# A change to a kernel

A Trainium2 kernel in Tile. Each change is traced through the code before it is run; then its result is given, and at the end why.

## The inputs

From the reference program:

~~~python
D_MODEL = 2048
BATCH = 1
SEQ = 512
DEPTH = 1
DEC_BATCH = 1
DEC_SEQ = 64
PAST_LEN = 128
CHUNK = 64
N_META = 16
Q_BLOCK = 128
EPS = 1e-6
N_DIFF_HEADS = 8
DIFF_HEAD_DIM = 64
DIFF_V_DIM = 2 * DIFF_HEAD_DIM
D_DIFF_QK = N_DIFF_HEADS * 2 * DIFF_HEAD_DIM
D_DIFF = N_DIFF_HEADS * DIFF_V_DIM
DIFF_SCALE = DIFF_HEAD_DIM ** -0.5
N_MLA_HEADS = 8
MLA_NOPE_DIM = 128
MLA_ROPE_DIM = 64
MLA_V_DIM = 128
MLA_Q_LORA = 512
MLA_KV_LORA = 256
D_MLA = N_MLA_HEADS * MLA_V_DIM
MLA_SCALE = (MLA_NOPE_DIM + MLA_ROPE_DIM) ** -0.5
ROPE_THETA = 10000.0
D_MIX = D_DIFF + D_MLA
D_IN = 2 * D_DIFF_QK + D_DIFF + MLA_Q_LORA + MLA_KV_LORA + MLA_ROPE_DIM
OFF_K = D_DIFF_QK
OFF_V = 2 * D_DIFF_QK
OFF_CQ = OFF_V + D_DIFF
OFF_CKV = OFF_CQ + MLA_Q_LORA
OFF_KR = OFF_CKV + MLA_KV_LORA
REL_BUCKETS = 32
REL_MAX_DIST = 128
D_FF = ((8 * D_MODEL // 3 + 255) // 256) * 256
kernel_name = 'hymba_diff_mla_streaming_encoder_step'
~~~

The reference program's inputs, by name, type and shape:

~~~text
x_prompt: float32 [1, 512, 2048]
x_sample: float32 [1, 64, 2048]
cache_diff_k: float32 [1, 1, 128, 8, 2, 64]
cache_diff_v: float32 [1, 1, 128, 8, 128]
cache_mla_ckv: float32 [1, 1, 128, 256]
cache_mla_krope: float32 [1, 1, 128, 64]
meta_tokens: float32 [16, 2048]
rel_bias: float32 [32, 8]
norm_attn_g: float32 [1, 2048]
w_in: float32 [1, 2048, 3904]
diff_lambda: float32 [1, 4, 64]
diff_subln_g: float32 [1, 128]
mla_q_norm_g: float32 [1, 512]
mla_w_uq: float32 [1, 512, 1536]
mla_kv_norm_g: float32 [1, 256]
mla_w_ukv: float32 [1, 256, 2048]
w_out: float32 [1, 2048, 2048]
norm_ffn_g: float32 [1, 2048]
ffn_w_gate: float32 [1, 2048, 5632]
ffn_w_up: float32 [1, 2048, 5632]
ffn_w_down: float32 [1, 5632, 2048]
final_norm_g: float32 [2048]
~~~

## The kernel

This version passes the check below. Parts that the changes do not touch are left out, as marked.

~~~python
import itertools
import math
from contextlib import ExitStack
import numpy as np
import concourse.bass as bass
import concourse.tile as tile
from concourse import mybir
from concourse._compat import with_exitstack
F32 = mybir.dt.float32
F32R = mybir.dt.float32r
AF = mybir.ActivationFunctionType
ALU = mybir.AluOpType
# ... lines 13 to 15 left out
P = 128
D = 2048
KC = D // P
SEQ, NM, NS, PAST = 512, 16, 64, 128
# ... lines 20 to 22 left out
TH = T // 2
TP = T + PAST
QH = TQ // 2
TPH = TP // 2
H = 8
DH = 64
# ... lines 29 to 35 left out
NREL = 656
OFF_K, OFF_V, OFF_CQ, OFF_CKV, OFF_KR = 1024, 2048, 3072, 3584, 3840
WR_BUFS, WH_BUFS, Z_BUFS, OT_BUFS = 2, 2, 3, 4
HELD = 2
class Streams:
    def __init__(self):
        self.now = 0.0
        self.live = []
        self.slots = {}
    def bank(self, name, bufs):
        self.slots[name] = [0.0] * bufs
    def take(self, name):
        free = self.slots[name]
        while not free or free[0] > self.now:
            yield max(free[0] - self.now, 0.01) if free else 0.1
        free.pop(0)
    def give(self, name, delay):
        self.slots[name].append(self.now + delay)
        self.slots[name].sort()
    def spawn(self, rank, gen, after=()):
        e = dict(rank=rank, gen=gen, ready=self.now, after=list(after), done=False)
        self.live.append(e)
# ... lines 58 to 76 left out
class OrderedTensorEngine:
    def __init__(self, tc, streams):
        self.tc, self.streams, self.pe = tc, streams, tc.nc.tensor
    def matmul(self, out, lhsT, rhs, start, stop):
        n = int(np.prod(rhs.shape[1:]))
        self.streams.now += max(n, 256) * (0.00042 if rhs.dtype == F32R else 0.00168)
        self.tc.keep_in_program_order(self.pe.matmul(out, lhsT, rhs, start=start, stop=stop))
# ... lines 84 to 96 left out
def encoder_step(
    ctx: ExitStack,
    tc: tile.TileContext,
    x_prompt, x_sample, cache_k, cache_v, cache_ckv, cache_kr, meta, rel_bias,
    g_attn, w_in, lam_p, g_sub, g_q, w_uq, g_kv, w_ukv, w_out, g_ffn, w_gate, w_up, w_down, g_fin,
    c_onehot, c_cos, c_sin, c_rot, c_ident, c_kmask, c_qmask,
    y_prompt, y_sample, nk_p, nv_p, nckv_p, nkr_p, nk_s, nv_s, nckv_s, nkr_s,
):
    nc = tc.nc
    V, S, Q, G = Engine(tc, nc.vector), Engine(tc, nc.scalar), Engine(tc, nc.sync), nc.gpsimd
    st = Streams()
    PE = OrderedTensorEngine(tc, st)
    cp = ctx.enter_context(tc.tile_pool(name="cp", bufs=1))
# ... lines 110 to 125 stand in the diff
        V.tensor_tensor(lo, src, f32(hi), op=ALU.subtract)
    def split(hi, lo, src):
        S.activation(hi, src, AF.Copy)
        sub_lo(lo, src, hi)
    def split_scaled(hi, lo, src, g):
        S.activation(hi, src, AF.Copy, scale=g)
        V.scalar_tensor_tensor(lo, src, g, f32(hi), op0=ALU.mult, op1=ALU.subtract)
    def rsqrt(r, v):
        S.activation(r, v, AF.Ln)
        S.activation(r, r, AF.Exp, scale=-0.5)
        V.tensor_tensor(v, v, r, op=ALU.mult)
        V.scalar_tensor_tensor(v, v, -0.5, r, op0=ALU.mult, op1=ALU.mult)
        V.scalar_tensor_tensor(r, v, 1.5, r, op0=ALU.add, op1=ALU.mult)
    def weights(src, kcs, cols, pool=None):
        pool = pool or wp
        wr = pool.tile([P, kcs, cols], F32, name="wr", tag="wr", bufs=WR_BUFS)
        load(wr, src)
        wh = pool.tile([P, kcs, cols], F32R, name="wh", tag="wh", bufs=WH_BUFS)
        wl = pool.tile([P, kcs, cols], F32R, name="wl", tag="wl", bufs=WH_BUFS)
        split(wh, wl, wr)
        return wh, wl
    def mm3(outs, wh, wl, xh, xl, start, stop):
        n = len(outs)
        for p, (w, x) in enumerate(((wh, xh), (wh, xl), (wl, xh))):
            for i in range(n):
                PE.matmul(outs[i], w, x[i], start=start and p == 0, stop=stop and p == 2)
    def halves(ap):
        n = ap.shape[1] // 2
        return [ap[:, 0:n], ap[:, n:2 * n]]
    def project(ps, wsrc, xs):
        n = xs[0][0].shape[1] // 2
        for hf in range(2):
            wh, wl = weights(
                wsrc[hf * 8 * P:(hf + 1) * 8 * P, :].rearrange("(k p) c -> p k c", p=P), 8, P)
            for k in range(8):
                kc = hf * 8 + k
                mm3([ps[:, 0, 0:n], ps[:, 1, 0:n]], wh[:, k, :], wl[:, k, :],
                    halves(xs[kc][0]), halves(xs[kc][1]), kc == 0, kc == KC - 1)
                yield 0
    def project_stacked(ps, wsrc, xs):
        n = xs[0][0].shape[1] // 2
        for hf in range(2):
            wr = wp.tile([P, 8, P], F32, name="wr", tag="wr", bufs=WR_BUFS)[:, :, 0:DH]
            load(wr, wsrc[hf * 8 * P:(hf + 1) * 8 * P, :].rearrange("(k p) c -> p k c", p=P))
            w = wp.tile([P, 8, P], F32R, name="wh", tag="wh", bufs=WH_BUFS)
            split(w[:, :, 0:DH], w[:, :, DH:P], wr)
            for k in range(8):
                kc = hf * 8 + k
                for j, x in enumerate(xs[kc]):
                    for i, xi in enumerate(halves(x)):
                        PE.matmul(ps[:, i, 0:n], w[:, k, :], xi, start=kc + j == 0, stop=kc + j == KC)
                yield 0
    def probabilities_times_values(pt_b, p5, vkeys, vpast, pool, tbanks, pso, pace, done):
        def evac(name, src, rows, cols):
            hi = pool.tile([P, cols], F32R, name=name + "h", tag="pkh", bufs=3)
            lo = pool.tile([P, cols], F32R, name=name + "l", tag="pkl", bufs=3)
            split(hi[0:rows], lo[0:rows], src[0:rows, 0:cols])
            return hi, lo
        def times_values(n, p, c0):
            rows = p[0].shape[0]
            vh, vl = (v[0:rows] for v in vkeys[n])
            ph, pl = p
            for m, (a, b) in enumerate(((vh, ph), (vh, pl), (vl, ph))):
                PE.matmul(po[:, c0:c0 + ph.shape[1]], a, b, start=(n == 0 and m == 0), stop=(n == 3 and m == 2))
        def cut(pair, rows, c0, c1):
            return tuple(t[0:rows, c0:c1] for t in pair)
        yield from st.take("po")
        po = pso.tile([P, 512], F32, name="po", tag="po")
        last = []
        for g, blocks in enumerate((((0, 0), (0, 1), (0, 2), (0, 3)), ((1, 0), (1, 1), (1, 2), (1, 3)),
# ... lines 196 to 198 left out
            bank, tbank = tbanks[g % len(tbanks)]
            yield from st.take(bank)
            tp = tbank()
            for n, (t, b) in enumerate(blocks):
                PE.transpose(tp[:, n * P:(n + 1) * P], pt_b[b][:, t * P:(t + 1) * P], ident)
            w = len(blocks) * P
            if g == 3:
                PE.transpose(tp[:, w:w + NS], p5[:, OWN:OWN + P], ident[0:NS, 0:NS])
                PE.transpose(tp[0:OWN, w + NS:w + 2 * NS], p5[:, 0:OWN], ident[0:NS, 0:NS])
                w += NS
            pair = evac(f"pk{g}", tp, P, w)
            if g == 3:
                own = [pool.tile([P, NS], F32R, name="p5" + x) for x in "hl"]
                split(own[0][0:OWN], own[1][0:OWN], tp[0:OWN, w:w + NS])
# ... lines 213 to 220 left out
            st.give(bank, 1.9)
# ... lines 222 to 224 left out
        done(po, 0, SEQ)
        st.give("po", 1.2)
        yield pace
        yield from st.take("po")
        po5 = pso.tile([P, 512], F32, name="po", tag="po")
        n = 0
        for (vh, vl), (ph, pl) in ((vpast, cut(pair, P, 256, 256 + NS)),
                                   ([v[0:OWN] for v in vkeys[4]], cut(own, OWN, 0, NS))):
            for a, b in ((vh, ph), (vh, pl), (vl, ph)):
                PE.matmul(po5[:, 0:NS], a, b, start=(n == 0), stop=(n == 5))
                n += 1
        done(po5[:, 0:NS], SEQ, TQ)
        st.give("po", 1.0)
    def scores(b, sp, passes):
# ... lines 239 to 244 left out
        for bank, w, k0 in pieces:
            for i, (q, k) in enumerate(passes):
                PE.matmul(sp[0:n, bank, 0:w], q[:, q0:q0 + n], k[:, k0:k0 + w],
                          start=i == 0, stop=i == len(passes) - 1)
        if flat:
            return n, W, sp[0:n, 0, 0:W], lambda t: t
        return n, W, sp[0:n, :, 0:W // 2], lambda t: t.rearrange("p (a b) -> p a b", a=2)
    def ev(ps, n=TH):
# ... lines 253 to 256 left out
    def sum_squares(bank, tiles, tile_of):
        n = tiles[0].shape[1]
        total = None
        for z in tiles:
# ... lines 261 to 263 left out
            if total is None:
# ... lines 265 to 268 left out
        yield from st.take(bank)
        pq = PSUMS[bank]()
        for i in range(2):
            PE.matmul(pq[:, i, 0:n // 2], ones, total[:, i * (n // 2):(i + 1) * (n // 2)], start=True, stop=True)
        return pq
    xspill = dp.tile([KC, P, TQ], F32, name="xspill")
    x1spill = dp.tile([KC, P, TQ], F32, name="x1spill")
    x2spill = dp.tile([KC, P, TQ], F32, name="x2spill")
# ... lines 277 to 279 left out
    mspill = [dp.tile([P, TQ], F32, name=f"mspill{h}") for h in range(KC)]
    kmask = dp.tile([P, TP], F32, name="kmask")
    qmask = dp.tile([P, TQ], F32, name="qmask")
    trow = dp.tile([H, NREL], F32, name="trow")
    tsk = dp.tile([H, P, NREL], F32, name="tsk")
    def skewed(h, first, rows, cols):
        return bass.AP(tsk.tensor, tsk.offset + h * P * NREL + first, [[NREL - 1, rows], [1, cols]])
    with ExitStack() as ph:
        xp = ph.enter_context(tc.tile_pool(name="xp", bufs=1))
        az = ph.enter_context(tc.tile_pool(name="az", bufs=1))
        pj = ph.enter_context(tc.tile_pool(name="pj", bufs=2, space=PSUM))
        pss = ph.enter_context(tc.tile_pool(name="pss", bufs=1, space=PSUM))
        pst = ph.enter_context(tc.tile_pool(name="pst", bufs=1, space=PSUM))
        pso = ph.enter_context(tc.tile_pool(name="pso", bufs=1, space=PSUM))
        def pjt():
            return pj.tile([P, 2, 512], F32, name="ps", tag="ps")
        def sbig(name="sp"):
            return pss.tile([P, 2, 512], F32, name=name, tag="sp")
        PSUMS.update(ps=pjt, sp=sbig)
        def tbank(name="tp"):
            return pst.tile([P, 512], F32, name=name, tag="tp")
# ... lines 301 to 304 left out
        LATE = ((9, "h"), (13, "h"), (13, "l"), (15, "h"), (15, "l"), (12, "h"), (12, "l"), (14, "h"), (14, "l"),
                (11, "l"), (9, "l"), (11, "h"), (10, "h"), (10, "l"), (8, "h"), (8, "l"))
        x = {}
        for k, w in [(k, "h") for k in range(7)] + list(LATE) + [(k, "l") for k in range(7)] + [(7, "h"), (7, "l")]:
            x[k, w] = x_room(k, w, f"x{w}{k}")
        xh, xl = [[x[k, w] for k in range(KC)] for w in "hl"]
        xs1 = list(zip(xh, xl))
        xsq = [(a[:, NM:T], b[:, NM:T]) for a, b in xs1]
        rb = az.tile([P, T], F32, name="rb", tag="rb")
        lamv = az.tile([P, 2], F32, name="lamv")
        ones = cp.tile([P, P], F32, name="ones")
        V.memset(ones, 1.0)
        tok = [(P * j, P) for j in range(4)] + [(SEQ, OWN)]
        ptr = pjt()
        psq, psk, psv = pjt(), pjt(), None
        for e in (V, S, Q):
            e.ordered = True
        with tc.tile_pool(name="xn", bufs=1) as xn, tc.tile_pool(name="xc", bufs=1, side="right") as xc:
            gains = xn.tile([P, P], F32, name="gains")
            V.memset(gains, 0.0)
# ... lines 325 to 344 stand in the diff
                    elif j == 4:
                        load(t[0:NM, :], x_prompt[SEQ - NM:SEQ, cs])
# ... lines 347 to 353 stand in the diff
                    both = sbig("pxt").rearrange("p a b -> p (a b)")
                    parts = [(both[:, 0:T], slice(0, T))]
                    outs = [both[:, o:o + n] for o, n in tok]
                else:
                    main, rest = tbank("pxa"), pso.tile([P, 512], F32, name="pxb", tag="po")
                    parts = [(main, slice(0, SEQ)), (rest[:, 0:OWN], slice(SEQ, T))]
                    outs = [main[:, o:o + n] for o, n in tok[:4]] + [rest[:, 0:OWN]]
                for j, (o, n) in enumerate(tok):
                    PE.transpose(outs[j], xt_in[cg, j][0:n, k * P:(k + 1) * P], ident[0:n, 0:n])
                xt = xn.tile([P, T], F32, name="xt", tag="xt", bufs=7)
                g = gA[:, kc:kc + 1]
                for src, c in parts:
                    split_scaled(xh[kc][:, c], xl[kc][:, c], src, g)
                    V.tensor_copy(xt[:, c], src)
                store(xspill[kc], xt[:, NM:T])
            def squares(cg, js):
                for j in js:
                    n = tok[j][1]
                    S.activation(junk[0:n], xt_in[cg, j][0:n], AF.Square, accum_out=ssp[0:n, j, cg:cg + 1])
            def raw_weights(pool, r0, c0):
                wr = pool.tile([P, 8, P], F32, name="wr", tag="wr", bufs=WR_BUFS)
                load(wr, w_in[r0:r0 + 8 * P, c0:c0 + P].rearrange("(k p) c -> p k c", p=P))
                return wr
            def split_raw(pool, wr):
                wh = pool.tile([P, 8, P], F32R, name="wh", tag="wh", bufs=WH_BUFS)
# ... lines 379 to 386 stand in the diff
            load_x(3)
            lamt = xc.tile([P, 4, DH], F32, name="lamt")
            load(lamt, lam_p.rearrange("a b -> (a b)").unsqueeze(0).to_broadcast([P, 4 * DH]).rearrange(
                "p (a b) -> p a b", a=4))
            pg = tbank("pg")
            PE.transpose(pg[:, 0:P], gains, ident)
            gT = cp.tile([P, rows], F32, name="gT")
# ... lines 394 to 413 stand in the diff
                    ws.append(split_raw((wp, xn)[kc // 2 - 2], raws[kc // 2]))
                elif kc == 8:
                    store(trow, trs)
                elif kc == 10:
                    ws.append(split_raw(wp, raws[4]))
                for i, ps in enumerate((psq, psk)):
                    wh, wl = ws[kc // 8 * 2 + i]
                    c0, n = ((NM, QH), (0, TH))[i]
                    mm3([ps[:, 0, 0:n], ps[:, 1, 0:n]], wh[:, kc % 8, :], wl[:, kc % 8, :],
                        halves(xh[kc][:, c0:T]), halves(xl[kc][:, c0:T]), kc == 0, kc == KC - 1)
            psv = sbig("psv")
            def first_values(hf):
                wh, wl = ws[4 + hf]
                for k in range(8):
                    kc = 8 * hf + k
                    mm3([psv[:, 0, 0:TH], psv[:, 1, 0:TH]], wh[:, k, :], wl[:, k, :],
                        halves(xh[kc]), halves(xl[kc]), kc == 0, kc == KC - 1)
# ... lines 431 to 436 left out
            ws.append(split_raw(wp, raws[5]))
            pb = [tbank("prb"), pso.tile([P, 512], F32, name="prb", tag="po")]
            for j, (o, n) in enumerate(tok):
                PE.matmul(pb[j // 4][:, o % SEQ:o % SEQ + n], rc[0:n, j:j + 1].to_broadcast([n, P]),
                          ident[0:n, 0:n], start=True, stop=True)
            for p, c in zip(pb, (slice(0, SEQ), slice(SEQ, T))):
# ... lines 443 to 453 left out
            for h in range(H):
                Q.dma_start(tsk[h], trow[h:h + 1, :].to_broadcast([P, NREL]))
# ... lines 456 to 461 left out
        both = [slice(0, DH), slice(DH, P)]
# ... lines 463 to 469 left out
            return kv.tile([P, 6, P], dtype, name=name, tag=tag, bufs=2)
        qs = [[[zl.tile([P, TQ], F32R, name=f"q{i}{c}{s}", tag=f"q{i}{c}{s}") for s in "sz"] for c in range(2)]
              for i in range(2)]
        for i in range(2):
            for c in range(2):
                G.memset(f32(qs[i][c][1][both[1 - c], :]), 0.0)
        pt_b = [ap.tile([P, P * (b + 2)], F32, name=f"p{b}") for b in range(4)]
        for b in range(4):
            G.memset(pt_b[b][:, NM + P * (b + 1):P * (b + 2)], 0.0)
# ... lines 479 to 484 stand in the diff
                PE.transpose(pa[:, j * P:(j + 1) * P], src32[:, j * P:(j + 1) * P], ident)
            na = ap.tile([P, 4, P], F32, name="na", tag="na")
# ... lines 487 to 492 stand in the diff
            PE.transpose(pb[0:OWN, 0:P], src32[:, SEQ:T], ident)
            nb = ap.tile([OWN, P], F32, name="nb", tag="nb")
            S.activation(nb, pb[0:OWN, 0:P], AF.Copy)
            store(dst_p[SEQ:SEQ + NM, :], nb[0:NM, :])
            store(dst_s, nb[NM:OWN, :])
            keep(na, nb)
            st.give("tp", 1.5)
        def split_keys(khs, kl, c0, src):
            n = src.shape[1]
            for c, kh in enumerate(khs):
                for r in both:
                    S.activation(kh[r, c0:c0 + n], src[both[c], :], AF.Copy)
                sub_lo(kl[both[c], c0:c0 + n], src[both[c], :], kh[both[c], c0:c0 + n])
        def keys(h, z, khs, kl):
            c = slice(h * P, (h + 1) * P)
            ck = ap.tile([P, P], F32, name="ck", tag="ck", bufs=2)
            load(ck, cache_k[:, c])
            yield 2.0
            yield from natural(z, nk_p[:, c], nk_s[:, c], lambda na, nb: None)
            yield from st.take("tp")
            pk = tbank("pck")
            PE.transpose(pk[:, 0:P], ck, ident)
            split_keys(khs, kl, T, pk[:, 0:P])
            st.give("tp", 2.0)
            yield 2.0
        def values(h, z, vh, vl):
            c = slice(h * P, (h + 1) * P)
            cv = ap.tile([P, P], F32, name="cv", tag="ck", bufs=2)
            load(cv, cache_v[:, c])
            split(vh[:, 5, :], vl[:, 5, :], cv)
            yield 1.2
            def keep(na, nb):
                split(vh[:, 0:4, :], vl[:, 0:4, :], na)
                split(vh[0:OWN, 4, :], vl[0:OWN, 4, :], nb)
            yield from natural(z, nv_p[:, c], nv_s[:, c], keep)
            yield 1.5
        def diff_attend(h, khs, kl, vh, vl):
            bias = ap.tile([P, 528], F32, name="bias")
            load(bias, skewed(h, 127, P, 528))
            G.memset(bias[0:64, 464:528], -BIG)
            bias5 = ap.tile([NS, P + NS], F32, name="bias5")
            load(bias5[:, 0:NS], skewed(h, 527, NS, NS))
            load(bias5[:, NS:NS + P], skewed(h, 399, NS, P))
            yield 3.0
            for b in range(5):
                ls = ap.tile([P, 2], F32, name="ls", tag="ls", bufs=4)
                es = []
                for c in range(2):
                    yield from st.take("sp")
# ... lines 542 to 550 left out
                    es.append(e)
                    st.give("sp", 1.2 + 0.0015 * W)
# ... lines 553 to 564 left out
            yield from probabilities_times_values(
                pt_b, p5, [(vh[:, t, :], vl[:, t, :]) for t in range(5)],
                (vh[:, 5, :], vl[:, 5, :]), ap, [("tp", tbank)], pso, 1.0,
                lambda po, lo_, hi_: S.activation(o32[:, lo_:hi_], po, AF.Copy))
# ... lines 569 to 571 left out
            yield from st.take("sp")
            pq = sbig("pq")
            for i in range(2):
                PE.matmul(pq[:, i, 0:QH], ones, sq[:, i * QH:(i + 1) * QH], start=True, stop=True)
# ... lines 576 to 579 left out
            if h < H - 1:
                store(mspill[h], o32)
            else:
                yield [released[h]]
                mix_rooms(h)
                split(mixh[h], mixl[h], o32)
            st.give("sp", 1.7)
            yield 2.0
        def key_latent_norm():
            pq = yield from sum_squares("sp", zs[4:6], ztile)
            v = ztile("v")
            V.tensor_scalar(hv(v), ev(pq), 1.0 / KVL, EPS, op0=ALU.mult, op1=ALU.add)
            st.give("sp", 1.5)
# ... lines 593 to 597 left out
            for j in range(5):
                o, n = tok[j]
                yield from st.take("tp")
                pn = tbank("pn")
                for i in range(2):
                    PE.transpose(pn[0:n, i * P:(i + 1) * P], zs[4 + i][:, o:o + n], ident)
                nn = ap.tile([P, 4, P], F32, name="nn", tag="na").rearrange("p a b -> p (a b)")
# ... lines 605 to 609 left out
                st.give("tp", 1.5)
# ... lines 611 to 613 left out
        att = [None] * H
        scored = [dict(done=False) for _ in range(H)]
        def projections():
            for h in range(H):
                ps = psq if h == 0 else pjt()
                if h:
                    yield from project(ps, w_in[:, h * P:(h + 1) * P], xsq)
# ... lines 621 to 630 left out
                ps = pjt() if h else psk
                if h:
                    yield from project(ps, w_in[:, OFF_K + h * P:OFF_K + (h + 1) * P], xs1)
# ... lines 634 to 641 left out
                ps = pjt() if h else psv
                if h:
                    yield from project(ps, w_in[:, OFF_V + h * P:OFF_V + (h + 1) * P], xs1)
# ... lines 645 to 648 left out
                if h == 0:
                    st.give("sp", 1.5)
                if h == H - 1:
                    st.spawn(2, latent_keys(), [scored[H - 1], att[H - 2]])
# ... lines 653 to 656 left out
            for i in (4, 5, 6, 0, 1):
                off = OFF_CQ + i * P
                ps = pjt()
                if i == 6:
                    yield from project_stacked(ps, w_in[:, OFF_KR:OFF_KR + DH], xs1)
                else:
                    yield from project(ps, w_in[:, off:off + P], xs1 if i > 3 else xsq)
# ... lines 664 to 671 left out
                elif i > 3:
                    V.tensor_tensor(hv(zs[i]), ev(ps), hv(rb), op=ALU.mult)
                    if i == 5:
                        key_norm.append(st.spawn(2, key_latent_norm()))
                else:
                    yield [scored[H - 2]]
                    query_latent(i, query_columns(ps))
            off = OFF_CQ + 2 * P
            ps = [pjt(), pjt()]
            for g in range(4):
                wh, wl = weights(w_in[g * 4 * P:(g + 1) * 4 * P, off:off + 2 * P].rearrange(
# ... lines 683 to 772 left out
        def latent_keys():
# ... lines 774 to 799 left out
            st.give("tp", 3.0)
# ... lines 801 to 808 left out
            yield from st.take("tp")
            pn = tbank("pn")
            for j, (o, n) in enumerate(tok):
                PE.transpose(pn[0:n, j * DH:(j + 1) * DH], kr[both[0], o:o + n], ident[0:DH, 0:DH])
            nn = ap.tile([P, 4, P], F32, name="nn", tag="na").rearrange("p a b -> p (a b)")
            V.tensor_copy(nn[:, 0:4 * DH], pn[:, 0:4 * DH])
            V.tensor_copy(nn[0:OWN, 4 * DH:5 * DH], pn[0:OWN, 4 * DH:5 * DH])
            st.give("tp", 1.5)
# ... lines 817 to 824 left out
        def latent_room():
# ... lines 826 to 828 left out
            aq.append(ph.enter_context(tc.tile_pool(name="aq", bufs=1, side="right", reuse_waits="tile")))
            for i in range(2):
# ... lines 831 to 835 left out
                probs.append((pb, p5))
            for i, tag in enumerate(("vl", "vh", "vl")):
                km_rooms.append(values_room(tag, f"km{i}").rearrange("p a b -> p (a b)")[:, 0:TP])
            km_rooms.append(aq[0].tile([P, TP], F32R, name="km3"))
            kw.append(aq[0].tile([P, 4, P], F32R, name="kw"))
            named["done"] = True
        km_rooms, kw = [], []
        def mix_out(first_out):
            for i in range(KC):
                if i == KC - HELD:
# ... lines 846 to 848 left out
                bank = "sp" if i in (0, 2) else "ps"
                yield from st.take(bank)
                ps = pjt() if bank == "ps" else sbig("pso")
                for k in range(8):
                    if i + k == 7:
                        yield [att[H - 1]]
# ... lines 855 to 860 left out
                load(x, xspill[i])
                V.tensor_tensor(hv(x, TQ), hv(x, TQ), ev(ps, QH), op=ALU.add)
                store(x1spill[i], x)
                st.give(bank, 1.5)
        prepared = dict(done=False)
        def q_project(wh, wl, name):
            yield from st.take("ps")
            ps = pjt()
# ... lines 869 to 876 left out
            st.give("ps", 1.5)
            return z
        w_uq4 = w_uq.rearrange("(k p) (h c) -> p k h c", p=P, h=H)
        w_ukv4 = w_ukv.rearrange("(k p) (h c) -> p k h c", p=P, h=H)
        turns = itertools.cycle(((9, "l"), (11, "h")))
        def weights4(src, shape, whole=True):
            n = int(np.prod(shape[1:]))
            def tile_at(k, w, dtype):
                t = x_room(k, w, "mw", dtype)[:, 0:n]
                if len(shape) == 3:
                    return t.rearrange("p (k c) -> p k c", k=shape[1])
                return t.rearrange("p (k a c) -> p k a c", k=shape[1], a=shape[2])
            wr = tile_at(*next(turns), F32)
            for k in range(shape[1]):
                load(wr[:, k], src[:, k])
            wh, wl = (tile_at(10, w, F32R) for w in "hl") if whole else (kw[0][:, 0:2, :], kw[0][:, 2:4, :])
            split(wh, wl, wr)
            return wh, wl
        def rotary_queries(j):
            wh, wl = weights4(w_uq4[:, :, 2 * j:2 * j + 2, 128:192], [P, 4, 2, 64])
            z = yield from q_project(wh, wl, "zq")
# ... lines 898 to 907 left out
        def pair_values(j):
# ... lines 909 to 911 left out
            for i, (o, n) in enumerate(tok + [(T, PAST)]):
                yield from st.take("tp")
                pv = tbank("pv")
# ... lines 915 to 917 left out
                split(vh[0:n, i, :], vl[0:n, i, :], pv[0:n, 0:256])
                st.give("tp", 1.6)
                yield 0.5
            valued[j].update(done=True, v=(vh, vl))
        def queries_keys(h):
            wh, wl = weights4(w_uq4[:, :, h, 0:P], [P, 4, P])
            z = yield from q_project(wh, wl, "zn")
            qnh, qnl = (x_room(14 + h % 2, w, f"qn{w}")[:, 0:TQ] for w in "hl")
            split(qnh, qnl, z)
            yield 0.5
            wh, wl = weights4(w_ukv4[:, :, h, 0:P], [P, 2, P], whole=False)
            yield from st.take("ps")
            ps = pjt()
# ... lines 931 to 937 left out
            split(kv3(kmh), kv3(kml), ps[:, :, 0:TPH])
            st.give("ps", 2.5)
            return (qnh, qnl), (kmh, kml)
        def latent_attend(h, qn, km):
# ... lines 942 to 944 left out
            for b in range(5):
                bank = "ps" if h == H - 1 and b % 2 else "sp"
                yield from st.take(bank)
                n, W, view, vw = scores(b, sbig() if bank == "sp" else pjt(), [
# ... lines 949 to 952 left out
                V.tensor_reduce(nm[0:n], view, axis=AX.XY if len(view.shape) == 3 else AX.X, op=ALU.max, negate=True)
# ... lines 954 to 957 left out
                st.give(bank, 1.2 + 0.002 * W)
# ... lines 959 to 963 left out
            c = slice(i * P, (i + 1) * P)
            o32 = x_room(9, "h", "o32", F32)[:, 0:TQ]
            tbanks = [("tp", tbank)] + [("sp", lambda: sbig("tp2")[:, 0, :])] * (h == H - 1)
            yield from probabilities_times_values(
                pb, p5, [(vh[:, t, c], vl[:, t, c]) for t in range(5)],
                (vh[:, 5, c], vl[:, 5, c]), aq[0], tbanks, pso, 0.0,
                lambda po, lo_, hi_: S.activation(o32[:, lo_:hi_], po, AF.Copy))
            store(mspill[8 + h], o32)
        lat = [None] * H
        asked = [dict(done=False) for _ in range(H)]
        valued = [dict(done=False) for _ in range(H // 2)]
        def heads():
            yield 4.5
            for j in range(H // 2):
                zr = yield from rotary_queries(j)
                for i in range(2):
                    h = 2 * j + i
                    if j:
                        yield [asked[h - 2]]
                    rotary_parts(i, zr)
                    if h == 0:
                        yield [named]
                    qk = yield from queries_keys(h)
                    lat[h] = st.spawn(h, latent_attend(h, *qk), [asked[h - 1]] if h else [])
                    yield 0.5
                if j:
# ... lines 990 to 996 stand in the diff
    PE = nc.tensor
    wp_cm.__exit__(None, None, None)
    def pool(name, side="left"):
        cm = tc.tile_pool(name=name, bufs=1, side=side, reuse_waits="tile")
        return cm.__enter__(), lambda: cm.__exit__(None, None, None)
    bc, close_bc = pool("bc", "right")
    rw, close_rw = pool("rw")
    sq2 = rw.tile([P, TQ], F32, name="sq2", tag="rows", bufs=2)
    rb2 = rw.tile([P, TQ], F32, name="rb2", tag="rows", bufs=2)
# ... lines 1006 to 1021 left out
        pin(V.tensor_tensor(lo, src, f32(hi), op=ALU.subtract))
# ... lines 1023 to 1031 left out
        for p, src in ((1, b11), (2, b21), (3, b22), (5, t5), (6, t6), (4, t4), (7, t7)):
            operand(m, p, src)
            yield
    def load_raw(pool, src, r0, nk, c0, bufs, tag="raw"):
        r = pool.tile([P, nk, 256], F32, name="raw", tag=tag, bufs=bufs)
        load(r, src[r0:r0 + nk * P, c0:c0 + 256].rearrange("(k p) c -> p k c", p=P))
# ... lines 1038 to 1042 left out
    def weight_tiles(wpool, n):
        if n == 8 or not spare:
            both = [wpool.tile([P, 8, P], F32R, name=x, tag=x, bufs=2) for x in ("wh", "wl")]
            if n == 8:
                return both
            spare.append([w[:, 4:8, :] for w in both])
            return [w[:, 0:4, :] for w in both]
        return spare.pop()
    def winograd(wpool, spool, raws, slots, take, banks=None, engine=V, step=lambda: None, stag=("ws", 3),
                 chain=()):
        first, last = not banks, take is not None
        banks = {} if banks is None else banks
        def split_weights(n, srcs):
            wh, wl = weight_tiles(wpool, n)
            k = 0
            for s in srcs:
                split(wh[:, k:k + s.shape[1], :], wl[:, k:k + s.shape[1], :], s)
                k += s.shape[1]
            return wh, wl
        def subtotal(n, engine, op, xs, ys):
            w = spool.tile([P, n, P], F32, name="ws", tag=stag[0], bufs=stag[1])
            k = 0
            for i in range(max(len(xs), len(ys))):
                m = min(x[i].shape[1] for x in (xs, ys) if len(x) > i)
                pick = lambda z: z[i] if len(z) > i and z[i].shape[1] == m else z[0][:, k:k + m, :]
# ... lines 1068 to 1070 left out
        vs = [r.rearrange("p (m t) (f c) -> p t f m c", t=2, f=2) for r in raws]
        n = sum(v.shape[3] for v in vs)
# ... lines 1073 to 1087 left out
        for p, name in chain or [(p, p) for p in ORDER]:
# ... lines 1089 to 1092 left out
            for k in range(n):
                hi, lo = operands[slots[k], p]
                for x in (hi, lo):
                    PE.matmul(banks[p], wh[:, k, :], x, start=first and new and k == 0 and x is hi, stop=False,
                              skip_group_check=not new)
            for k in range(n):
                hi, lo = operands[slots[k], p]
                PE.matmul(banks[p], wl[:, k, :], hi, start=False, stop=last and k == n - 1,
                          skip_group_check=not new)
            if last:
                take(p, banks)
            step()
    ma, close_ma = pool("ma")
    for tag, cols, bufs in (("x", TQ, 3), ("xg", TQ, 2), ("bs", QH, 4), ("wr", 4 * P, WR_BUFS),
                            ("wh", 4 * P, WH_BUFS), ("wl", 4 * P, WH_BUFS)):
        ma.tile([P, cols], F32, name=tag, tag=tag, bufs=bufs)
    mx, close_mx = pool("mx")
    mixed = [[mx.tile([P, TQ], F32R, name=f"m{w}{h}") for w in "hl"] for h in reversed(range(H))][::-1]
# ... lines 1111 to 1114 left out
    ws = {}
# ... lines 1116 to 1119 left out
    def fetch(n):
        if n < 2 * KC:
            i, r0 = n // 2, 1024 + n % 2 * 512
            src = w_out[r0:r0 + 512, i * P:(i + 1) * P].rearrange("(k p) c -> p k c", p=P)
            if n < 2:
                wr, wh, wl = (bc.tile([P, 2, QH], t, name=f"b{p}_5").rearrange("p a b -> p (a b)")[
                    :, 0:4 * P].rearrange("p (k c) -> p k c", k=4) for p, t in zip(((2, 4, 5), (6, 3, 7))[n], (F32, F32R, F32R)))
                G.dma_start(wr, src)
                split(wh, wl, wr)
                ws[n] = wh, wl
            else:
                ws[n] = weights(src, 4, P, pool=ma)
    def mix_times(i, ps, ks):
        for k in ks:
            wh, wl = ws[2 * i + k // 4]
            mm3(ps, wh[:, k % 4, :], wl[:, k % 4, :], halves(mixh[k]), halves(mixl[k]), k == 0, k == H - 1)
    V.ordered = S.ordered = True
    fetch(0)
    for h in range(H):
        if h == 3:
            fetch(1)
        elif h == H - 1:
            fetch(2)
            fetch(3)
        (G if h < H - 1 else Q).dma_start(f32(mixl[h]), mspill[8 + h])
        S.activation(mixh[h], f32(mixl[h]), AF.Copy)
        V.tensor_tensor(mixl[h], f32(mixl[h]), f32(mixh[h]), op=ALU.subtract)
    V.ordered = S.ordered = False
    early = [[pmt()[:, 0:QH] for _ in range(2)] for _ in range(2)]
    for i in range(KC):
        x = ma.tile([P, TQ], F32, name="x", tag="x", bufs=3)
        load(x, x1spill[i])
        if i == 0:
            for j in range(2):
                mix_times(j, early[j], range(H - 1))
        if i < 2:
            ps = early[i]
            mix_times(i, ps, range(H - 1, H))
            fetch(4 + i)
        else:
            ps = [pmt()[:, 0:QH] for _ in range(2)]
            for hf in range(2):
                mix_times(i, ps, range(4 * hf, 4 * hf + 4))
                ws.pop(2 * i + hf)
                fetch(2 * i + hf + 2)
# ... lines 1165 to 1173 left out
        S.activation(xg, x, AF.Copy, scale=gF[:, i:i + 1])
# ... lines 1175 to 1198 left out
    def combined(c11, c12, c21, c22, chain):
# ... lines 1200 to 1210 left out
        def take(p, banks):
            if p == 1:
                room = fb.tile([P, 2, QH], F32, name="s", tag="parts", bufs=2)
                s.update({1: room[:, 0, :], 2: room[:, 1, :]})
                S.activation(s[1], banks[1], AF.Copy)
            elif p == 6:
                V.tensor_tensor(s[2], s[1], banks[6], op=ALU.add)
                V.tensor_tensor(c12, s[2], banks[5], op=ALU.add)
            elif p == 3:
                V.tensor_tensor(c12, c12, banks[3], op=ALU.add)
            elif p == 7:
                V.tensor_tensor(s[2], s[2], banks[7], op=ALU.add)
                V.tensor_tensor(c22, s[2], banks[5], op=ALU.add)
                V.tensor_tensor(c21, s[2], banks[4], op=ALU.add)
            elif p == 2:
                V.tensor_tensor(c11, s[1], banks[2], op=ALU.add)
# ... lines 1227 to 1242 left out
        pin(V.tensor_tensor(lo, f32(lo), f32(hi), op=ALU.subtract))
# ... lines 1244 to 1315 left out
    for u in range(FC // 2):
        out = {}
        for which, wsrc in (("g", w_gate), ("u", w_up)):
            first = turn == 0
            raws = []
# ... lines 1321 to 1327 left out
            take = combined(*quarters(c[:, 0, :], c[:, 1, :]), chain)
            ending = u == FC // 2 - 1 and which == "u"
            if ending:
# ... lines 1331 to 1336 left out
                def take(p, banks):
                    combine(p, banks)
                    if p in (2, 7, 3, 4):
                        q = {2: 0, 3: 1, 4: 2, 7: 3}[p]
                        G.tensor_tensor(w[q], w[q], g[q], op=ALU.mult)
# ... lines 1342 to 1410 left out
    def down_rows(m0, n, d, slots, step):
        raws = fetched.pop((m0, d))
        y11, y12, y21, y22 = *y[2 * d], *y[2 * d + 1]
        parts = {1: (y11,), 5: (y22,), 6: (y12,), 2: (y11,), 7: (y22,), 3: (y12,), 4: (y21,)}
        def take(p, banks):
            for c in parts[p]:
                V.tensor_tensor(c, c, banks[p], op=ALU.add)
        winograd(fw, fs, raws, slots, take, step=step, chain=CHAIN)
# ... lines 1419 to 1422 left out
    def squares(i, h):
        alone = i == 0 or h and i > KC - 4
        t, c = room(names if alone else sums)[:, 0:QH], y[i][h]
        if h or i % 2 == 0:
            S.activation(t, c, AF.Square)
        else:
            G.tensor_tensor(t, c, c, op=ALU.mult)
        S.activation(c, c, AF.Copy, scale=gE[:, i:i + 1])
        if alone:
            sqs[h].append(t)
        else:
            G.tensor_tensor(sqs[h][0], sqs[h][0], t, op=ALU.add)
    def finish(h, ahead):
# ... lines 1436 to 1442 left out
        held = []
# ... lines 1444 to 1458 left out
        for i, (q, j) in enumerate(groups):
# ... lines 1460 to 1466 left out
            cs = slice(q * 512, (q + 1) * 512)
# ... lines 1468 to 1474 left out
    for bi, n in enumerate(blocks):
        slots = [(first + k) % 8 for k in range(n)]
# ... lines 1477 to 1505 left out
        else:
# ... lines 1507 to 1512 left out
            names, rows = iter(free[:-6]), (itertools.cycle(free[-6:]), iter(free))
# ... lines 1514 to 1570 left out
def kernel(**inputs):
# ... lines 1572 to 1575 left out
    def add(name, a):
        arrays[name] = a
        args.append(nc.dram_tensor(name, a.shape, mybir.dt.from_np(a.dtype), kind="ExternalInput").ap())
    for name, shape in _INS.items():
# ... lines 1580 to 1582 left out
    for i, (shape, _) in enumerate(_OUTS):
        args.append(nc.dram_tensor(f"out_{i}", shape, F32, kind="ExternalOutput").ap())
# ... lines 1585 to 1588 left out
~~~

## The check

Each version is built for the chip and then run in the instruction-level simulator with its race detector on. The run must end, and the outputs must be finite and agree with the reference within bounds. A version can fail by a data race, a semaphore race, a deadlock, NaN or inf, wrong values, a read of memory that it has not written, or a refusal by the build. The simulator fills memory that was never written with NaN and refuses most reads of bytes that still belong to an earlier tile. Tile gives a tile its slot at its first write; tiles of one tag take their slots in the order in which the code first writes them, while other ready work may be reordered; a deadlock over slots is found when the kernel is built.

## Change 1, to the kernel above

~~~diff
--- before.py
+++ after.py
@@ -110,16 +110,11 @@
     dp = ctx.enter_context(tc.tile_pool(name="dp", bufs=1, space=DRAM))
     wp_cm = tc.tile_pool(name="wp", bufs=2)
     wp = wp_cm.__enter__()
-    S.preload_act_table_set("natural_log_exp_and_others")
     def load(dst, src):
         Q.dma_start(dst, src)
     def store(dst, src):
         Q.dma_start(dst, src)
-    def const(name, shape, src):
-        t = cp.tile(shape, F32, name=name)
-        load(t, src)
-        return t
-    ident = const("ident", [P, P], c_ident)
+    ident = cp.tile([P, P], F32, name="ident")
     def f32(ap):
         return ap.bitcast(F32)
     def sub_lo(lo, src, hi):
@@ -325,20 +320,25 @@
             rows = 0
             for g in (g_attn, g_ffn, g_fin, g_q, g_kv, g_sub):
                 n = g.shape[0] // P
-                load(gains[rows:rows + n, :], g.rearrange("(c p) -> c p", p=P))
+                S.dma_start(gains[rows:rows + n, :], g.rearrange("(c p) -> c p", p=P))
                 rows += n
+                if g is g_attn:
+                    S.dma_start(ident, c_ident)
             oh = xc.tile([32, NREL], F32, name="oh")
-            load(oh, c_onehot)
+            S.dma_start(oh, c_onehot)
             rbt = xc.tile([32, H], F32, name="rbt")
-            load(rbt, rel_bias)
+            S.dma_start(rbt, rel_bias)
+            S.preload_act_table_set("natural_log_exp_and_others")
             ssp = az.tile([P, 5, 4], F32, name="ssp")
             V.memset(ssp, 1.0)
             junk = xn.tile([P, 512], F32, name="junk")
             xt_in = {}
-            def load_x(cg):
-                cs = slice(cg * 512, (cg + 1) * 512)
+            def load_x(cg, c0=0, c1=512):
+                cs = slice(cg * 512 + c0, cg * 512 + c1)
                 for j, (o, n) in enumerate(tok):
-                    t = xn.tile([P, 512], F32, name="xn", tag=f"xn{j}", bufs=4)
+                    if c0 == 0:
+                        xt_in[cg, j] = xn.tile([P, 512], F32, name="xn", tag=f"xn{j}", bufs=4)
+                    t = xt_in[cg, j][:, c0:c1]
                     if j == 0:
                         load(t[0:NM, :], meta[:, cs])
                         load(t[NM:P, :], x_prompt[0:P - NM, cs])
@@ -347,7 +347,6 @@
                         load(t[NM:OWN, :], x_sample[:, cs])
                     else:
                         load(t, x_prompt[o - NM:o - NM + n, cs])
-                    xt_in[cg, j] = t
             def transpose_x(kc):
                 cg, k = kc // 4, kc % 4
                 if kc % 2 == 0:
@@ -379,8 +378,17 @@
                 wl = pool.tile([P, 8, P], F32R, name="wl", tag="wl", bufs=WH_BUFS)
                 split(wh, wl, wr)
                 return wh, wl
-            load_x(0)
-            raws = [raw_weights(wp, 0, 0), raw_weights(xn, 0, OFF_K)]
+            def first_weights(hf):
+                for i, c0 in enumerate((0, OFF_K)):
+                    if not hf:
+                        raws.append((wp, xn)[i].tile([P, 8, P], F32, name="wr", tag="wr", bufs=WR_BUFS))
+                    load(raws[i][:, 4 * hf:4 * hf + 4, :], w_in[4 * hf * P:4 * (hf + 1) * P, c0:c0 + P].rearrange(
+                        "(k p) c -> p k c", p=P))
+            raws, ws = [], []
+            load_x(0, 0, 256)
+            first_weights(0)
+            load_x(0, 256, 512)
+            first_weights(1)
             load_x(1)
             raws += [raw_weights(wp, 8 * P, 0), raw_weights(xn, 8 * P, OFF_K)]
             load_x(2)
@@ -394,20 +402,27 @@
             V.tensor_copy(gT, pg[:, 0:rows])
             gA, gF, gE, gq, gkv, g08 = (gT[:, a:b] for a, b in ((0, 16), (16, 32), (32, 48), (48, 52), (52, 54), (54, 55)))
             trs = xc.tile([H, NREL], F32, name="trs")
-            for i, (a, b) in enumerate(((0, 512), (512, NREL))):
-                PE.matmul(ptr[0:H, i, 0:b - a], rbt, oh[:, a:b], start=True, stop=True)
-                V.tensor_copy(trs[:, a:b], ptr[0:H, i, 0:b - a])
-            squares(0, range(5))
+            def relative_biases():
+                for i, (a, b) in enumerate(((0, 512), (512, NREL))):
+                    PE.matmul(ptr[0:H, i, 0:b - a], rbt, oh[:, a:b], start=True, stop=True)
+                    V.tensor_copy(trs[:, a:b], ptr[0:H, i, 0:b - a])
+            def split_first(i, hf):
+                if not hf:
+                    ws.append([(wp, xn)[i].tile([P, 8, P], F32R, name=x, tag=x, bufs=WH_BUFS) for x in ("wh", "wl")])
+                c = slice(4 * hf, 4 * hf + 4)
+                split(ws[i][0][:, c, :], ws[i][1][:, c, :], raws[i][:, c, :])
             transpose_x(0)
-            ws = [split_raw(wp, raws[0])]
+            split_first(0, 0)
+            split_first(1, 0)
             transpose_x(1)
-            ws.append(split_raw(xn, raws[1]))
             for kc in range(KC):
-                if kc:
-                    if kc + 1 < KC:
-                        transpose_x(kc + 1)
-                if kc > 3:
-                    squares(kc // 4, ((), (0,), (1, 2), (3, 4))[kc % 4])
+                if kc and kc + 1 < KC:
+                    transpose_x(kc + 1)
+                if kc in (1, 2):
+                    split_first(kc - 1, 1)
+                if kc == 3:
+                    relative_biases()
+                squares(kc // 4, ((), (0,), (1, 2), (3, 4))[kc % 4])
                 if kc in (2, 5):
                     raws.append(raw_weights(wp, kc // 5 * 8 * P, OFF_V))
                 if kc in (4, 6):
@@ -479,6 +494,7 @@
         p5 = ap.tile([NS, OWN + P], F32, name="p5")
         G.memset(p5[:, 0:NM], 0.0)
         def natural(src32, dst_p, dst_s, keep):
+            yield from st.take("na")
             yield from st.take("tp")
             pa = tbank("pna")
             for j in range(4):
@@ -487,6 +503,7 @@
             V.tensor_copy(na, pa.rearrange("p (j c) -> p j c", j=4))
             store(dst_p[0:SEQ, :].rearrange("(j p) c -> p j c", p=P), na)
             st.give("tp", 1.9)
+            st.give("na", 5.5)
             yield 1.0
             yield from st.take("tp")
             pb = tbank("pnb")
@@ -990,7 +1007,7 @@
                     yield [lat[2 * j - 1]]
                 yield from pair_values(j)
             prepared["done"] = True
-        for name, n in (("ps", 0), ("sp", 0), ("tp", 1), ("po", 1)):
+        for name, n in (("ps", 0), ("sp", 0), ("tp", 1), ("po", 1), ("na", 1)):
             st.bank(name, n)
         st.spawn(9, projections())
         st.run()
~~~

### Trace

1. Hunks in diff order.
 - Hunk 1: the activation table preload and the `const` helper go. `ident` becomes a bare `cp.tile` [128,128] with no load beside it.
 - Hunk 2: the gains, `ident`, `oh` and `rbt` are loaded by `S.dma_start`, and the preload follows them. `load_x` gains columns `c0, c1` and makes the `xn{j}` tile only when `c0 == 0`.
 - Hunk 3: the store into `xt_in` at the end of `load_x` goes.
 - Hunk 4: `first_weights(hf)` loads `raws[0]` and `raws[1]` (tag `wr`) in halves, interleaved with two half loads of x.
 - Hunk 5: the `ptr` matmuls and the `trs` copies move into `relative_biases()`, called at `kc == 3`. The splits of the first weights are halved (`wh`, `wl`). `squares` for group 0 moves into the loop.
 - Hunks 6 and 7: `natural` takes and gives a stream bank "na".
 - Hunk 8: "na" is registered with one slot.

2. `ident`: who writes it before its first read? `g_attn` is the first item of the gains loop, so `S.dma_start(ident, c_ident)` is traced in trip 0. The first reads are `PE.transpose(pg[:, 0:P], gains, ident)` and the transposes in `transpose_x(0)`, both later. Tile adds the wait. A DMA from the ScalarE queue is HWDGE, and a plain fp32 copy is allowed there. `V.memset(gains, 0.0)` precedes the gains loads and overlaps them, so Tile orders that pair. Whether a left-out line still calls `const` cannot be seen; no printed line does.

3. The preload now comes after the DMAs in code, with S ordered. The first activations are in `split_scaled`, `split_first` and `squares`, all after it. That closes the table question.

4. `load_x(0, 0, 256)`: `cs` = 0:256, five tiles are made, `t = xt_in[0, j][:, 0:256]`. `load_x(0, 256, 512)`: `cs` = 256:512, no new tile, `t` is columns 256:512 of the same tile. `load_x(3)`: `cs` = 1536:2048 and `t` is the full 512. For j = 0, rows 0:16 come from `meta` and rows 16:128 from `x_prompt[0:112]`. For j = 4, rows 0:16 come from the prompt and rows 16:80 from the sample. Source and destination widths agree. Each tag `xn{j}` has 4 buffers for 4 groups, so no slot is reused.

5. `first_weights(0)`: `raws` becomes [wp tile, xn tile], and chunks 0:4 come from rows 0:512. `first_weights(1)`: chunks 4:8 come from rows 512:1024. All 8 chunks are written. `raws, ws = [], []` precedes the first call, so both names exist.

6. Splits: `split_first(0,0)` and `split_first(1,0)` make `ws[0]` and `ws[1]` and fill chunks 0:4. Trip 0 reads chunk 0. At kc = 1 `split_first(0,1)` fills chunks 4:8 of `ws[0]`, and at kc = 2 `split_first(1,1)` those of `ws[1]`. Trip 4 is the first to read chunk 4. Does the third `wr` of `wp`, made at kc = 2 for the values, have a slot? `raws[0]` is last read at kc = 1, so yes. At kc = 5 `raws[5]` needs the slot of `raws[2]`, last read by the split at kc = 4, earlier in program order. The third `wh` in `wp` comes at kc = 10, after the last read of `ws[0]` at kc = 7. All of these slots come free.

7. `squares`: kc = 1, 2, 3 give group 0 its rows (0,), (1,2), (3,4), and kc = 13, 14, 15 give group 3 its rows. All 20 columns of `ssp` are written, as before.

8. `relative_biases` and PSUM. The pool is `pj = ... bufs=2, space=PSUM`, and `pjt` makes [128, 2, 512] fp32, 4 KiB per partition or two banks, all under tag `ps`. Three tiles are made: `ptr = pjt()` and `psq, psk, psv = pjt(), pjt(), None`. Two slots serve three tiles, so the order of first writes decides.
 - Before: `ptr` was written ahead of the loop (slot 0). `psq` took slot 1 at kc = 0. `psk` took slot 0 once the `trs` copies had read `ptr`. Nothing there depended on later work.
 - After, kc = 0: `mm3` with `ps = psq` is the first write of tag `ps` (slot 0), and `ps = psk` the second (slot 1). `ptr` has not been written, and a `tile()` call alone takes no slot.
 - kc = 1, 2: both tiles keep accumulating.
 - kc = 3: `PE.matmul(ptr[0:H, 0, 0:512], rbt, oh[:, 0:512], ...)` is the first write of `ptr`. It needs a slot of tag `ps`.

9. Can `psq` or `psk` be released before that? Their accumulations run with `stop` at `kc == KC - 1`, that is kc = 15. They are consumed in `projections()` by `ps = psq if h == 0 else pjt()` and `ps = pjt() if h else psk`, after the loop. So the slot that the `ptr` matmul needs opens only after the matmuls of kc = 3 to 15 and later evacuations.

10. Could those matmuls pass the `ptr` matmul? `OrderedTensorEngine.matmul` calls `self.tc.keep_in_program_order(...)` on each one, and `PE` is that wrapper here. The `psq` matmuls of kc = 3 stand behind the `ptr` matmul in program order. The cycle is: `ptr` matmul waits for release of `psq` or `psk`; the release waits for their matmuls at kc = 15; those wait for the `ptr` matmul. The `trs` copies sit on V, whose `ordered` flag is True, ahead of the later `sub_lo` work that those matmuls also need, so a second path closes the same cycle.

11. Is there another place for `ptr`? The other PSUM pools are `pss` (2 banks), `pst` (1) and `pso` (1). With the 4 banks of `pj` that is all 8 banks per partition that the Trainium skill's page "PSUM — Partial Sum Buffer" gives. The tag has two slots in any case. Might an earlier line write `ptr`? The code from its creation to the loop is shown across the hunks and printed lines, and only `relative_biases` writes it.

12. Bank "na": `natural` takes "na", then "tp", and gives "tp" then "na". The other printed users of tag `na` do not take "na", so no holder of "tp" waits for "na". `st.bank("na", 1)` runs before `st.run()`, so `take` finds a slot. No cycle arises there.

13. Ranking: step 8 with step 10 is certain on every schedule and is met when Tile assigns slots at build. The halved loads, splits and squares are sound. The version is expected to stop with a deadlock over the PSUM tag `ps`, before any value can be compared.

Verdict before the run: it deadlocks (chance of passing: 4 in 100).

### Result

The version deadlocked.

~~~text
DeadlockException: Deadlock detected!
Tile ps_144 (needed by I-358, InstMatmult from kernel.py::83) is waiting for a slot of tag 'ps' (without tag= or offset=, a tile's tag is its name) of pool 'pj' (bufs=2); all of that tag's slots are held by ps_145, ps_146.
If the tiles on a line above must be live at the same time, raise bufs= for their tag or give some of them another tag.
  line 1602, in kernel: with tile.TileContext(nc) as tc:
~~~

## Trying a fix

Steps 8 to 10 found this: `ps_144` is `ptr`, `I-358` its first matmul, and `ps_145`, `ps_146` are `psq`, `psk` in the two slots of `pj`. The late `relative_biases()` needs another home; tag `sp`, used briefly in the loop, has the same shape.

~~~diff
--- before.py
+++ after.py
@@ -311,5 +311,4 @@
         V.memset(ones, 1.0)
         tok = [(P * j, P) for j in range(4)] + [(SEQ, OWN)]
-        ptr = pjt()
         psq, psk, psv = pjt(), pjt(), None
         for e in (V, S, Q):
@@ -404,4 +403,5 @@
             trs = xc.tile([H, NREL], F32, name="trs")
             def relative_biases():
+                ptr = sbig("ptr")
                 for i, (a, b) in enumerate(((0, 512), (512, NREL))):
                     PE.matmul(ptr[0:H, i, 0:b - a], rbt, oh[:, a:b], start=True, stop=True)
~~~

At `kc == 3` the previous `sp` tile is that of `transpose_x(4)`, whose readers are already issued; `ptr` is read by the two `trs` copies before `transpose_x(6)` claims the slot. No wait points forward, and PSUM stays at 8 banks. The `trs` store at `kc == 8` still follows. Remaining risks are a left-out use of `ptr` and the new "na" pacing, whose give precedes `keep` and which no run has yet tested. Chance of passing: 86 in 100.

The patched version passed the check.

The run confirms that `ptr` on tag `sp` lets the build finish and the outputs agree; the patched version was not run on a chip. The patch cures the fault for the check and keeps the late `relative_biases()`. It adds an ordering on tag `sp`: `transpose_x(6)` now waits for the `trs` copies. Calling `relative_biases()` ahead of the loop would be another place, at the cost of that move. The "na" pacing was not tested alone.

## Why change 1 failed

The deciding rule, a slot at the first write rather than at the `tile()` call, is stated with the check. Before the change, the `ptr` matmuls were traced ahead of the loop, and the `trs` copies that free the tile followed them at once. `psk` could then take the slot of `ptr` without waiting for any matmul of the loop.

On a chip. The build stops while the instructions are being ordered, so no program exists and nothing reaches a chip.

The trace in hindsight. The forecast was right. Step 8 decided it, by ordering the first writes of tag `ps` against its two slots, and steps 9 and 10 closed the cycle.

The result settles that `psq` and `psk` are not freed before the `ptr` matmul. Step 10 gives two paths that close the cycle, the tensor-engine order and the order on V. The message names neither, and they were not run apart from each other.

The trace named no second fault. The patched version keeps the halved loads, the splits, the moved `squares` and bank "na", and it passed with all of them together, which agrees with steps 4 to 7 and 12. Step 2 rightly left a call of `const` in unseen lines open, and no run raised an error about it.

To carry over. When the first write of a tile is moved, list the first writes of its tag again and check that a slot can come free for it without needing any instruction that must itself run after that write. Where the `tile()` call stands does not reserve the slot.
